# A change to a kernel

A Trainium2 kernel in raw Bass. Each change is traced through the code before it is run; then its result is given, and at the end why.

## The inputs

From the reference program:

~~~python
D_MODEL = 1024
BATCH = 1
SEQ = 2048
DEPTH = 1
CHUNK = 64
MIX_WIDTH = D_MODEL
SSM_WIDTH = MIX_WIDTH // 2
POOL_WIDTH = MIX_WIDTH - SSM_WIDTH
SSM_GROUP = 16
SSM_GROUPS = SSM_WIDTH // SSM_GROUP
SSM_STATE = 64
POOL_WINDOWS = (2, 4, 8, 16)
POOL_GROUPS = len(POOL_WINDOWS)
POOL_GROUP_WIDTH = POOL_WIDTH // POOL_GROUPS
D_FF = ((8 * D_MODEL // 3 + 255) // 256) * 256
CONV_WIDTH = 3
N_MOD = 6
EPS = 1e-6
DT_MIN = 1e-3
DT_MAX = 1e-1
kernel_name = "hymba_s5_pool_convffn_block"
_drawn_inputs = setup_inputs
def setup_inputs(seed: int = 0) -> dict:
    key = jax.random.key(seed)
    ks = jax.random.split(key, 32)
    def nrm(k, shape, scale):
        return jax.random.normal(k, shape, jnp.float32) * scale
    L = DEPTH
    G, P, H = SSM_GROUPS, SSM_STATE, SSM_GROUP
    n_idx = jnp.arange(P, dtype=jnp.float32)
    return {
        "x": nrm(ks[0], (BATCH, SEQ, D_MODEL), 1.0),
        "c": nrm(ks[1], (BATCH, D_MODEL), 1.0),
        "w_ada": nrm(ks[2], (L, D_MODEL, N_MOD * D_MODEL), D_MODEL ** -0.5),
        "b_ada": nrm(ks[3], (L, N_MOD * D_MODEL), 0.02),
        "g_norm_mix": 1.0 + nrm(ks[4], (L, D_MODEL), 0.02),
        "w_in": nrm(ks[5], (L, D_MODEL, MIX_WIDTH), D_MODEL ** -0.5),
        "ssm_lam_re": -0.5 + nrm(ks[6], (L, G, P), 0.01),
        "ssm_lam_im": math.pi * n_idx + nrm(ks[7], (L, G, P), 0.01),
        "ssm_log_dt": jax.random.uniform(ks[8], (L, G), jnp.float32,
                                         math.log(DT_MIN), math.log(DT_MAX)),
        "ssm_b_re": nrm(ks[9], (L, G, P, H), (2 * H) ** -0.5),
        "ssm_b_im": nrm(ks[10], (L, G, P, H), (2 * H) ** -0.5),
        "ssm_c_re": nrm(ks[11], (L, G, H, P), (2 * P) ** -0.5 * 4.0),
        "ssm_c_im": nrm(ks[12], (L, G, H, P), (2 * P) ** -0.5 * 4.0),
        "ssm_d": nrm(ks[13], (L, SSM_WIDTH), 1.0),
        "w_glu": nrm(ks[14], (L, SSM_WIDTH, 2 * SSM_WIDTH), SSM_WIDTH ** -0.5),
        "b_glu": nrm(ks[15], (L, 2 * SSM_WIDTH), 0.02),
        "w_pool": nrm(ks[16], (L, POOL_GROUPS, POOL_GROUP_WIDTH, POOL_GROUP_WIDTH),
                      POOL_GROUP_WIDTH ** -0.5),
        "b_pool": nrm(ks[17], (L, POOL_GROUPS, POOL_GROUP_WIDTH), 0.02),
        "pool_scale": 1.0 + nrm(ks[18], (L, POOL_WIDTH), 0.1),
        "w_out": nrm(ks[19], (L, MIX_WIDTH, D_MODEL), MIX_WIDTH ** -0.5),
        "g_norm_ffn": 1.0 + nrm(ks[20], (L, D_MODEL), 0.02),
        "w_up": nrm(ks[21], (L, D_MODEL, 2 * D_FF), D_MODEL ** -0.5),
        "w_conv": nrm(ks[22], (L, CONV_WIDTH, D_FF), CONV_WIDTH ** -0.5),
        "b_conv": nrm(ks[23], (L, D_FF), 0.02),
        "w_down": nrm(ks[24], (L, D_FF, D_MODEL), D_FF ** -0.5),
        "g_norm_final": 1.0 + nrm(ks[25], (D_MODEL,), 0.02),
    }
def setup_inputs(seed=0):
    import zlib
    import numpy as np
    out = dict(_drawn_inputs(seed))
    spreads = {}
    factors = {'g_norm_mix': 6.071,
     'ssm_lam_re': 8.0,
     'b_glu': 8.0,
     'b_pool': 7.339,
     'g_norm_ffn': 4.52,
     'b_conv': 7.508,
     'g_norm_final': 2.798}
    for name, (base, spread) in spreads.items():
        noise = np.random.default_rng([zlib.crc32(name.encode()), seed]).standard_normal(out[name].shape)
        drawn = base * np.exp(spread * noise) if base else spread * noise
        out[name] = __import__('jax').numpy.asarray(drawn.astype(out[name].dtype))
    for name, factor in factors.items():
        out[name] = (out[name] * factor).astype(out[name].dtype)
    return out
~~~

## The kernel

This version passes the check below. Parts that the changes do not touch are left out, as marked.

~~~python
import math
from contextlib import ExitStack
import numpy as np
import concourse.bass as bass
from concourse import mybir
F32 = mybir.dt.float32
F32R = mybir.dt.float32r
BF16 = mybir.dt.bfloat16
I32 = mybir.dt.int32
ALU = mybir.AluOpType
ACT = mybir.ActivationFunctionType
P = 128
D = 1024
SEQ = 2048
KD = D // P
SSM_W = 512
POOL_W = 512
G, H, NS = 32, 16, 64
CH = 8
# ... lines 20 to 27 left out
TB = 512
NB = SEQ // TB
TA = 256
TF = 1024
# ... lines 32 to 38 left out
class Chain:
    def __init__(self, eng, sem):
        self.eng, self.sem, self.n = eng, sem, 0
    def link(self, ins):
        self.n += 1
        ins.then_inc(self.sem, 1)
        self.eng.wait_ge(self.sem, self.n)
    def done(self, ins, sem, n):
        ins.then_inc(sem, 1)
        self.eng.wait_ge(sem, n)
# ... lines 49 to 51 left out
    def at(self, name, kib, shape, dtype=F32):
        size = int(np.prod(shape[1:])) * (2 if dtype == BF16 else 4)
        assert kib * 1024 + size <= SBUF_BYTES, name
        return self.nc.alloc_sbuf_tensor_at(name, list(shape), dtype, offset=self.base + int(kib * 1024))
# ... lines 56 to 60 left out
def prepare(nc, S, I):
    m = S.map
    ps = S.ps
    sem = S.sem
    ctx = ExitStack()
    kern = m.at("kern", 3, [H, G, P])
    zpad = m.at("zpad", 19, [H, G, 112])
    b_in = [m.at(f"b_in{i}", 59.25 + 2 * i, [P, G, H]) for i in range(2)]
    c_rows = m.at("c_rows", 63.25, [P, 2, 4, 2 * NS])
    c_t = m.at("c_t", 67.25, [P, 2, G, H])
    t5 = [m.at(f"t5_{i}", 71.25 + 2 * i, [P, G, H]) for i in range(2)]
    lam_rows = m.at("lam_rows", 75.25, [G, 2, 2 * NS])
    x9 = m.at("x9", 77.25, [P, 9, G])
# ... lines 74 to 83 stand in the diff
    dt = m.at("dt", 87.5, [P, G])
    ex = [m.at(f"exp_t{i}", 88 + 1.0 * i, [P, 8 * G]) for i in range(4)]
    exi = m.at("exp_i", 92, [P, 8 * G], I32)
# ... lines 87 to 91 left out
    ls = m.at("ls", 100, [P, 8, G])
    wre = m.at("wre", 101, [P, 8, G])
    wim = m.at("wim", 102, [P, 8, G])
# ... lines 95 to 140 stand in the diff
        for i, name in enumerate(("ssm_lam_re", "ssm_lam_im")):
            for dup in range(2):
                d(lam_rows[:, i, dup * NS:(dup + 1) * NS], I[name][0]).then_inc(ld_small, 16)
        d(dt[:], I["ssm_log_dt"][0:1, :].to_broadcast([P, G])).then_inc(ld_small, 16)
        for i, name in enumerate(("ssm_b_re", "ssm_b_im")):
            for dup in range(2):
                d(b_in[i][dup * NS:(dup + 1) * NS], I[name][0].rearrange("g p h -> p g h")).then_inc(ld_small, 16)
        for i, name in enumerate(("ssm_c_re", "ssm_c_im")):
            for dup in range(2):
# ... lines 150 to 157 stand in the diff
        nc.scalar.activation(sn[:], ang[:], ACT.Sin).then_inc(sin_ready, 1)
        nc.scalar.activation(cs[:], ang[:], ACT.Sin, scale=0.5).then_inc(sin_ready, 1)
        for i in range(2):
            act.wait_ge(ct_ready, 4 * (i + 1))
# ... lines 162 to 181 stand in the diff
        act.wait_ge(it_copied, NQ)
# ... lines 183 to 189 stand in the diff
        act.wait_ge(kr_done, 1)
        d(S.kpad[:, :, 112:240].rearrange("g h n -> h g n"), kern[:]).then_inc(S.kpad_st, 16)
    @block.gpsimd
    def _(pool):
        ch = Chain(pool, pch)
        nc.gpsimd.memset(S.ones[:], 1.0).then_inc(id_ready, 1)
        nc.gpsimd.memset(zpad[:], 0.0).then_inc(zp_ready, 1)
        ch.link(nc.gpsimd.memset(S.ident[:], 0.0))
        ch.link(nc.gpsimd.memset(S.swap[:], 0.0))
        nc.gpsimd.affine_select(out=S.ident[:], in_=S.ident[:], compare_op=ALU.not_equal, fill=1.0, base=0,
                                pattern=[[-1, P]], channel_multiplier=1).then_inc(id_ready, 1)
        ch.link(nc.gpsimd.affine_select(out=S.swap[:], in_=S.swap[:], compare_op=ALU.not_equal, fill=1.0, base=-NS,
# ... lines 202 to 207 stand in the diff
        L = ch.link
        V = nc.vector
        TT, TS, STT = V.tensor_tensor, V.tensor_scalar, V.scalar_tensor_tensor
        def expf(out, x, n):
            t, k, r, p = (e[:, 0:n] for e in ex)
            L(TS(x, x, 88.0, -87.0, ALU.min, ALU.max))
            L(TS(t, x, 1.0 / math.log(2.0), ROUND, ALU.mult, ALU.add))
            L(TS(k, t, -ROUND, None, ALU.add))
            L(STT(r, k, -LN2_PARTS[0], x, ALU.mult, ALU.add))
            L(STT(r, k, -LN2_PARTS[1], r, ALU.mult, ALU.add))
            L(TS(p, r, 1.0 / 5040, None, ALU.mult))
            for c in (720, 120, 24, 6, 2, 1):
                L(STT(p, p, 1.0 / c, r, ALU.add, ALU.mult))
            L(TS(t, k, 127.0, 8388608.0, ALU.add, ALU.mult))
            L(V.tensor_copy(exi[:, 0:n], t))
            L(STT(out, p, 1.0, exi[:, 0:n].bitcast(F32), ALU.add, ALU.mult))
        dve.wait_ge(ld_small, 16 * 14)
# ... lines 225 to 252 left out
        L(TS(sm[2][:], lc[:, 0], -1.0, None, ALU.add))
        L(TT(sm[3][:], sm[2][:], lre, ALU.mult))
        L(TT(sm[4][:], ls[:, 0], lim, ALU.mult))
        L(TT(sm[3][:], sm[3][:], sm[4][:], ALU.add))
        L(TT(wre[:, 0], sm[3][:], sm[1][:], ALU.mult))
# ... lines 258 to 261 left out
        wr0 = wre[:, 0:1, :].to_broadcast([P, 7, G])
        wi0 = wim[:, 0:1, :].to_broadcast([P, 7, G])
# ... lines 264 to 266 left out
        L(TT(wre[:, 1:8], a, b, ALU.subtract))
        L(TT(a, lc[:, 0:7], wi0, ALU.mult))
        L(TT(b, ls[:, 0:7], wr0, ALU.mult))
        L(TT(wim[:, 1:8], a, b, ALU.add))
        re, im = slice(0, NS), slice(NS, P)
# ... lines 272 to 278 stand in the diff
        TS(y9[im, 1:9], lc[im], -1.0, None, ALU.mult)
        V.memset(x9[re, 0], 1.0)
# ... lines 281 to 302 stand in the diff
        TT(kern[:, :, 0:H], kern[:, :, 0:H], ekern[:], ALU.add).then_inc(kr_done, 1)
    @block.tensor
    def _(pe):
        T = nc.tensor
        pe.wait_ge(id_ready, 3)
        pe.wait_ge(ld_small, 16 * 14)
        for i in range(2):
            T.transpose(ps[0][:, i * G:(i + 1) * G], lam_rows[:, i, :], S.ident[0:G, 0:G]).then_inc(lamt, 1)
# ... lines 311 to 337 stand in the diff
            if q >= 2:
                pe.wait_ge(it_copied, q - 1)
# ... lines 340 to 346 stand in the diff
                pe.wait_ge(kr_copied, q - 1)
            for g in range(4 * q, 4 * q + 4):
                T.matmul(ps[2 + q % 2][0:H, (g % 4) * P:(g % 4 + 1) * P], it[:, g, CH - 1, :],
                         cl[:, g, 0:8, :].rearrange("p t h -> p (t h)"), start=True, stop=True).then_inc(kr, 1)
    ctx.close()
def rstd_steps(nc, link, out, ss, tmp, half_root):
    V = nc.vector
    m, r = tmp
    link(V.tensor_scalar(m, ss, 1.0 / D, EPS, ALU.mult, ALU.add))
    link(V.reciprocal(r, m))
    half_root(out, r)
    link(V.tensor_tensor(r, out, out, ALU.mult))
    link(V.tensor_tensor(r, r, m, ALU.mult))
    link(V.tensor_scalar(r, r, -0.5, 1.5, ALU.mult, ALU.add))
    link(V.tensor_tensor(out, out, r, ALU.mult))
def project(nc, S, I):
    m, ps, sem = S.map, S.ps, S.sem
# ... lines 364 to 366 left out
    xb, wraw, ld_x, ld_w = S.xb, S.wraw, S.ld_x, S.ld_w
# ... lines 368 to 377 left out
    whi, wlo_u, wlo_p = sem("a_whi"), sem("a_wlou"), sem("a_wlop")
    sq, root_in, root = sem("a_sq"), sem("a_root_in"), sem("a_root")
    xn, tr, hi, fu, lo, mm_u, mm_p, ev_u, ev_p = (sem("a_" + n) for n in ("xn", "tr", "hi", "full", "lo", "mmu", "mmp", "ev_u", "ev_p"))
    u_st = [sem("a_ust0"), sem("a_ust1")]
    dch, pch = sem("a_dch"), sem("a_pch")
    block = ctx.enter_context(nc.Block())
    @block.sync
    def _(sp):
        for k in range(2, KD):
            sp.wait_ge(whi, k - 1)
            sp.wait_ge(wlo_u, k - 1)
            sp.wait_ge(wlo_p, k - 1)
            sp.dma_start(wraw[k % 2][:], S.w_in[:, k, :]).then_inc(ld_w[k % 2], 16)
        for b in range(NBA):
            if b + 2 < NBA:
                sp.wait_ge(tr, KD * (b + 1))
                sp.dma_start(xb[b % 2][:], S.x_v[b + 2]).then_inc(ld_x[b % 2], 16)
            for j in range(NJ):
                n = NJ * b + j
                sp.wait_ge(ev_u, n + 1)
                sp.dma_start(S.u[n * P:(n + 1) * P, :], usb[n % 2][:]).then_inc(u_st[n % 2], 16)
        for i in range(2):
            sp.wait_ge(u_st[i], 16 * NBA * NJ // 2)
    @block.scalar
    def _(act):
# ... lines 403 to 411 left out
        def weights(k):
            act.wait_ge(ld_w[k % 2], 16 * (k // 2 + 1))
            nc.scalar.copy(wh[:, k], wraw[k % 2][:]).then_inc(whi, 1)
        def high(b, k):
# ... lines 416 to 419 left out
            nc.scalar.activation(full[k % 2][:], ps[k % 2][:, 0:TA], ACT.Identity, bias=S.b1[:, k:k + 1],
                                 scale=S.a1[:, k:k + 1]).then_inc(fu, 1)
        def evac(b):
            for j in range(NJ):
# ... lines 424 to 427 left out
                nc.scalar.copy(usb[n % 2][:], ps[2 + j][:]).then_inc(ev_u, 1)
# ... lines 429 to 439 left out
    def _(pool):
        ch = Chain(pool, pch)
        L = ch.link
        Q = nc.gpsimd
        TT = Q.tensor_tensor
        for k in range(KD):
            pool.wait_ge(whi, k + 1)
            TT(wl[:, k, SSM_W:], wraw[k % 2][:, SSM_W:], wh[:, k, SSM_W:].bitcast(F32), ALU.subtract).then_inc(wlo_p, 1)
        ec, es, cs, sn = S.ec, S.es, S.cs, S.sn
        pool.wait_ge(S.mats_st, 32)
        L(Q.tensor_copy(ec[:, :, 0], cs[:, 7]))
        L(Q.tensor_copy(es[:, :, 0], sn[:, 7]))
        w = 1
        for lev in range(7):
            for a in range(0, w, ET):
                n = min(ET, w - a)
                src, dst, t = slice(a, a + n), slice(w + a, w + a + n), et[:, :, 0:n]
                cw = cs[:, 7 + lev, :].unsqueeze(2).to_broadcast([P, G, n])
                sw = sn[:, 7 + lev, :].unsqueeze(2).to_broadcast([P, G, n])
                L(TT(ec[:, :, dst], ec[:, :, src], cw, ALU.mult))
                L(TT(t, es[:, :, src], sw, ALU.mult))
                L(TT(ec[:, :, dst], ec[:, :, dst], t, ALU.subtract))
                L(TT(es[:, :, dst], es[:, :, src], cw, ALU.mult))
                L(TT(t, ec[:, :, src], sw, ALU.mult))
                L(TT(es[:, :, dst], es[:, :, dst], t, ALU.add))
            w *= 2
    @block.vector
    def _(dve):
        V = nc.vector
        ch = Chain(dve, dch)
# ... lines 470 to 507 left out
    def _(pe):
        T = nc.tensor
# ... lines 510 to 549 left out
def scan(nc, S, I):
    m, ps, sem = S.map, S.ps, S.sem
# ... lines 552 to 555 left out
    im = m.at("s_i", 87, [P, G, P])
# ... lines 557 to 571 left out
    ld_m, ld_u, u_q, tr_u, ut_c, s_mm, s_c, s_j, m_used, z_ready, j2, x_ready, y_mm, y_act, y_tr, y_c = (
        sem("s_" + n) for n in ("ld_m", "ld_u", "u_q", "tr_u", "ut_c", "smm", "sc", "sj", "m_used", "z_ready", "j2",
                                "x_ready", "y_mm", "y_act", "y_tr", "y_c"))
    dch, pch, count, inv_count = sem("s_dch"), sem("s_pch"), sem("s_count"), sem("s_inv")
    u_v = S.u.rearrange("(h c t) n -> h c t n", h=2, t=CH)
    block = ctx.enter_context(nc.Block())
    @block.sync
    def _(sp):
        sp.dma_start(us[:], u_v[0]).then_inc(ld_u, 16)
        sp.wait_ge(S.mats_st, 32)
        sp.dma_start(im[:].rearrange("p g n -> p (g n)"), S.mats[:, 0, :]).then_inc(ld_m, 16)
        sp.dma_start(om[:].rearrange("p g n -> p (g n)"), S.mats[:, 1, :]).then_inc(ld_m, 16)
        sp.wait_ge(S.kpad_st, 32)
        for s in range(CH):
            o = (CH - 1 - s) * H
            sp.dma_start(tm[s * H:(s + 1) * H], S.kpad[:, :, o:o + P].rearrange("g h n -> h g n")).then_inc(ld_m, 16)
        sp.wait_ge(tr_u, NQ)
        sp.dma_start(us[:], u_v[1]).then_inc(ld_u, 16)
# ... lines 590 to 601 left out
    def _(pe):
        T = nc.tensor
# ... lines 604 to 618 left out
        def swap(i):
# ... lines 620 to 622 left out
            T.matmul(ps[2][:], S.swap[:], ss[:], start=True, stop=True).then_inc(s_j, 1)
        def swap_back(i):
# ... lines 625 to 627 left out
            T.matmul(ps[3][:], S.swap[:], zz[i % 2][:].rearrange("p g n -> p (g n)"), start=True, stop=True).then_inc(j2, 1)
# ... lines 629 to 651 left out
    def _(act):
        def gather(i):
# ... lines 654 to 659 left out
            nc.scalar.copy(uq[:], us[:, :, c:c + QG * H].rearrange("p t (g h) -> p g t h", g=QG)).then_inc(u_q, 1)
        def flipped(i):
# ... lines 662 to 664 left out
            nc.scalar.copy(ut[i % 4][:], ps[0][:]).then_inc(ut_c, 1)
            if i + 1 < NQ2:
                gather(i + 1)
        def entered(i):
# ... lines 669 to 671 left out
            nc.scalar.copy(ss[:], ps[1][:]).then_inc(s_c, 1)
# ... lines 673 to 682 left out
        def back(i):
# ... lines 684 to 686 left out
            for r in range(2):
                act.wait_ge(y_tr, i - 1 + r + 1)
                dst = S.yt[:, q // 2, half * HALF:(half + 1) * HALF].rearrange("p (c t) -> p t c", t=CH)
                nc.scalar.copy(dst[:, 4 * r:4 * r + 4, :], ps[6 + r][:].rearrange("p (t c) -> p t c", t=4)).then_inc(y_c, 1)
# ... lines 691 to 693 left out
    def _(dve):
        V = nc.vector
        ch = Chain(dve, dch)
        L = ch.link
        TT = V.tensor_tensor
# ... lines 699 to 702 left out
        def scan_item(i):
# ... lines 704 to 711 left out
            V.tensor_tensor(zf, zf, bf, ALU.add).then_inc(m_used, 1)
# ... lines 713 to 718 left out
        def turn_on(i):
# ... lines 720 to 729 left out
            V.tensor_copy(carry[:, gs].unsqueeze(2), x[:, :, NCH:NCH + 1]).then_inc(x_ready, 1)
# ... lines 731 to 738 left out
    def _(pool):
        ch = Chain(pool, pch)
        L = ch.link
        Q = nc.gpsimd
        L(Q.iota(ri[:], [[1, HALO]], base=1, channel_multiplier=0))
        L(Q.tensor_copy(rt[:], ri[:]))
        for w in range(4):
            Q.tensor_scalar(rc[:, w], rt[:], float(WINDOWS[w]), None, ALU.min).then_inc(count, 1)
        pool.wait_ge(inv_count, 1)
        for w, win in enumerate(WINDOWS):
            for half in (1, 0):
                o = half * HALF
                cur, sh, n = S.pt[:, w, o:o + HALO + HALF], 1, 0
                while sh < win:
                    nxt, lo = pl[n % 2], 2 * sh - 1
                    L(Q.tensor_tensor(nxt[:, lo:], cur[:, lo:], cur[:, lo - sh:HALO + HALF - sh], ALU.add))
                    cur, sh, n = nxt[:], sh * 2, n + 1
                if half == 0:
                    L(Q.tensor_tensor(rt[:], cur[:, HALO:2 * HALO], rc[:, w], ALU.mult))
                L(Q.tensor_scalar(cur[:, HALO:], cur[:, HALO:], 1.0 / win, None, ALU.mult))
                if half == 0:
                    L(Q.tensor_copy(cur[:, HALO:2 * HALO], rt[:]))
                L(Q.tensor_tensor(S.pt[:, w, o + HALO:o + HALO + HALF], cur[:, HALO:],
                                  S.pt[:, w, o + HALO:o + HALO + HALF], ALU.subtract))
    ctx.close()
def mix(nc, S, I):
    m, ps, sem = S.map, S.ps, S.sem
# ... lines 766 to 768 left out
    S.oh = m.at("m_oh", 67.25, [P, KM, D], F32R)
    S.ol = m.at("m_ol", 99.25, [P, KM, D], F32R)
    gh = m.at("m_gh", 131.25, [P, KG, 2 * SSM_W], F32R)
    gl = m.at("m_gl", 147.25, [P, KG, 2 * SSM_W], F32R)
    yhh = m.at("m_yh", 163.25, [P, KG, TB], F32R)
    yhl = m.at("m_yl", 171.25, [P, KG, TB], F32R)
    raw = [m.at(f"m_raw{i}", 179.25 + 4 * i, [P, D]) for i in range(2)]
# ... lines 776 to 784 stand in the diff
        return (gh, gl, n) if n < KG else (S.oh, S.ol, n - KG)
    @block.sync
    def _(sp):
        wg = I["w_glu"][0].rearrange("(k p) n -> p k n", p=P)
        wo = I["w_out"][0].rearrange("(k p) n -> p k n", p=P)
        for n in range(NW):
            if n >= 2:
                sp.wait_ge(whi, n - 1)
                sp.wait_ge(wlo, n - 1)
            sp.dma_start(raw[n % 2][:], wg[:, n] if n < KG else wo[:, n - KG]).then_inc(ld_g[n % 2], 16)
            if n == 1:
                sp.dma_start(wp[:], I["w_pool"][0].rearrange("g c d -> c g d")).then_inc(ld_s, 16)
# ... lines 797 to 802 stand in the diff
        n = 0
        def weight(n):
            h, _, k = wraw(n)
            act.wait_ge(ld_g[n % 2], 16 * (n // 2 + 1))
            nc.scalar.copy(h[:, k], raw[n % 2][:]).then_inc(whi, 1)
        for n in range(KG):
            weight(n)
        for b in range(NB):
            if b:
                act.wait_ge(mm, 8 * b)
            nc.scalar.copy(yhh[:], S.yt[:, :, b * TB:(b + 1) * TB]).then_inc(yhi, 1)
            for t in range(4):
                i = 4 * b + t
                act.wait_ge(mm, 8 * b + 2 * t + 2)
                if i >= 2:
                    act.wait_ge(ys, i - 1)
                nc.scalar.activation(sig[i % 2][:], ps[2 * (i % 2) + 1][:], ACT.Sigmoid, bias=col[:, 4 + t:5 + t]).then_inc(sg, 1)
            for n in range(KG + 2 * b, KG + 2 * b + 2):
                weight(n)
    @block.vector
    def _(dve):
        V = nc.vector
        dve.wait_ge(ld_s, 64)
        def weight(n):
# ... lines 827 to 832 stand in the diff
            bs = slice(b * TB, (b + 1) * TB)
            dve.wait_ge(yhi, b + 1)
            V.tensor_tensor(yhl[:], S.yt[:, :, bs], yhh[:].bitcast(F32), ALU.subtract).then_inc(ylo, 1)
            dve.wait_ge(ylo, b + 1)
            for w in range(4):
                i = 4 * b + w
                dve.wait_ge(pmm, i + 1)
                V.tensor_scalar(S.pt[:, w, HALO + b * TB:HALO + (b + 1) * TB], ps[4 + i % 2][:], col[:, 8 + w:9 + w],
                                col[:, 12 + w:13 + w], ALU.add, ALU.mult).then_inc(pev, 1)
            for t in range(4):
                i = 4 * b + t
# ... lines 844 to 855 stand in the diff
                if i >= 2:
                    pe.wait_ge(pev, i - 1)
                T.matmul(ps[4 + i % 2][:], wp[:, w], S.pt[:, w, HALO + b * TB:HALO + (b + 1) * TB], start=True,
                         stop=True).then_inc(pmm, 1)
            pe.wait_ge(wlo, KG)
# ... lines 861 to 866 stand in the diff
                    for k in range(KG):
# ... lines 868 to 873 stand in the diff
    m, ps, sem = S.map, S.ps, S.sem
    ctx = ExitStack()
    NT = TF // P
    NO = 2 * NT
# ... lines 878 to 881 left out
    acc = m.at("f_acc", 67.25, [P, NT, D])
# ... lines 883 to 886 left out
    slot = [m.at(f"f_slot{i}", 131.25 + 4 * i, [P, D]) for i in range(3)]
    mh = [m.at(f"o_mh{i}", 159.25 + 8 * i, [P, KM, P], F32R) for i in range(2)]
    ml = [m.at(f"o_ml{i}", 163.25 + 8 * i, [P, KM, P], F32R) for i in range(2)]
    xt = [m.at(f"o_x{i}", 175.25 + 4 * i, [P, D]) for i in range(2)]
    xg = m.at("o_xg", 183.25, [P, D])
    gb = m.at("o_gate", 187.25, [P, D])
# ... lines 893 to 908 left out
    ld_b, ld_x, x_st, h_st = sem("o_ldb"), [sem("o_ldx0"), sem("o_ldx1")], [sem("o_xst0"), sem("o_xst1")], sem("o_hst")
    mhi, mlo, om, xg_r, x1r, sq, root_in, root, xnr, tr, hta, htb = (
        sem("o_" + n) for n in ("mhi", "mlo", "mm", "xg", "x1", "sq", "ri", "ro", "xn", "tr", "hta", "htb"))
    ld_cw, cwt, cw_ok, dch = sem("f_ldcw"), sem("f_cwt"), sem("f_cwok"), sem("f_dch")
    ld_s = [sem(f"f_ld{i}") for i in range(3)]
    h2hi, h2lo, uhi, ulo, dhi, dlo, upg, upv, gev, chn, cvd, hal, sil, prod, vhi, vlo, dmm, dad = (
        sem("f_" + n) for n in ("h2hi", "h2lo", "uhi", "ulo", "dhi", "dlo", "upg", "upv", "gev", "chn", "cvd", "hal",
                                "sil", "prod", "vhi", "vlo", "dmm", "dad"))
    ld_g, ld_r, gated, t1, sq2, root_in2, root2, oo_r, o_st = (
        sem("z_" + n) for n in ("ldg", "ldr", "gated", "t1", "sq", "ri", "ro", "oo", "ost"))
    w_up = I["w_up"][0].rearrange("(p k) n -> p k n", k=KD)
    w_dn = I["w_down"][0]
    V, A, T, Q = nc.vector, nc.scalar, nc.tensor, nc.gpsimd
# ... lines 922 to 924 left out
    block = ctx.enter_context(nc.Block())
    def tail_dmas(sp, pas):
# ... lines 927 to 933 left out
        def store_o(t):
            n = pas * NT + t
            sp.wait_ge(oo_r, n + 1)
            sp.dma_start(I["out"][0, n * P:(n + 1) * P, :], acc[:, t]).then_inc(o_st, 16)
# ... lines 938 to 943 left out
    def _(sp):
        for i in range(3):
            sp.dma_start(crow[i * NF:(i + 1) * NF, :], I["w_conv"][0, i].rearrange("(j p) -> j p", p=P)).then_inc(ld_cw, 16)
        sp.dma_start(crow[3 * NF:4 * NF, :], I["b_conv"][0].rearrange("(j p) -> j p", p=P)).then_inc(ld_cw, 16)
        sp.dma_start(gb[:], S.gates[0:1, :].to_broadcast([P, D])).then_inc(ld_b, 16)
        def load_x(n):
# ... lines 950 to 952 left out
            sp.dma_start(xt[n % 2][:], I["x"][0, n * P:(n + 1) * P, :]).then_inc(ld_x[n % 2], 16)
# ... lines 954 to 979 left out
        for pas in range(NP):
# ... lines 981 to 1010 left out
            if pas == 0:
# ... lines 1012 to 1016 left out
                sp.dma_start(gt[:], S.gates[1:2, :].to_broadcast([P, D])).then_inc(ld_g, 16)
                sp.dma_start(gf[:], I["g_norm_final"].rearrange("(a d) -> a d", a=1).to_broadcast([P, D])).then_inc(ld_g, 16)
# ... lines 1019 to 1022 left out
        sp.wait_ge(o_st, 16 * NT * NP)
    @block.scalar
    def _(act):
        def split(n):
            if n >= 2:
                act.wait_ge(om, 2 * (n - 1))
            A.copy(mh[n % 2][:, 0:4], S.yt[:, :, n * P:(n + 1) * P]).then_inc(mhi, 1)
            A.copy(mh[n % 2][:, 4:8], S.pt[:, :, HALO + n * P:HALO + (n + 1) * P]).then_inc(mhi, 1)
# ... lines 1031 to 1050 left out
        def up_high(pas, j, b, guard):
            for part in (1, 0):
# ... lines 1053 to 1056 left out
                A.copy(uh[b][:, part].rearrange("p k n -> p (k n)"), slot[i][:]).then_inc(uhi, 1)
        def down_high(pas, j, b, guard):
# ... lines 1059 to 1061 left out
            A.copy(dh[b][:], slot[2][:]).then_inc(dhi, 1)
        def hidden(pas, j, b, guard):
            J = pas * NF + j
            for t in range(2):
# ... lines 1066 to 1069 left out
                A.copy(gs[:, 2 + t * 512:2 + (t + 1) * 512], ps[t][:]).then_inc(gev, 1)
# ... lines 1071 to 1073 left out
            for t in range(2):
                act.wait_ge(prod, 2 * J + t + 1)
                A.copy(ah[b][:, t * 512:(t + 1) * 512], full[t][:]).then_inc(vhi, 1)
        def tail(pas, g):
            for t in range(4 * g, 4 * g + 4):
# ... lines 1079 to 1082 left out
                A.activation(gs[:, 0:D], acc[:, t], ACT.Square, accum_out=st[:, 0, t:t + 1]).then_inc(sq2, 1)
            act.wait_ge(root_in2, 2 * pas + g + 1)
            A.activation(st[:, 1, 4 * g:4 * g + 4], st[:, 3, 4 * g:4 * g + 4], ACT.Sqrt).then_inc(root2, 1)
        for pas in range(NP):
            if pas == 0:
                act.wait_ge(mlo, 2 * NM)
            for k in range(KD):
# ... lines 1090 to 1093 left out
                A.copy(h2h[:, k], slot[i][:]).then_inc(h2hi, 1)
# ... lines 1095 to 1116 left out
    def _(pool):
        for n in range(NM):
            for part, src in ((0, S.yt[:, :, n * P:(n + 1) * P]), (1, S.pt[:, :, HALO + n * P:HALO + (n + 1) * P])):
                c = slice(4 * part, 4 * part + 4)
                pool.wait_ge(mhi, 2 * n + part + 1)
                Q.tensor_tensor(ml[n % 2][:, c], src, mh[n % 2][:, c].bitcast(F32), ALU.subtract).then_inc(mlo, 1)
        def up_low(pas, j, b):
            for part in (1, 0):
                pool.wait_ge(uhi, 2 * (pas * NF + j) + (1 if part else 2))
                Q.tensor_tensor(ul[b][:, part].rearrange("p k n -> p (k n)"), slot[1 - part][:],
                                uh[b][:, part].rearrange("p k n -> p (k n)").bitcast(F32), ALU.subtract).then_inc(ulo, 1)
        def down_low(pas, j, b):
            pool.wait_ge(dhi, pas * NF + j + 1)
            Q.tensor_tensor(dl[b][:], slot[2][:], dh[b][:].bitcast(F32), ALU.subtract).then_inc(dlo, 1)
        for pas in range(NP):
            for k in range(KD):
                pool.wait_ge(h2hi, pas * KD + k + 1)
                Q.tensor_tensor(h2l[:, k], slot[k % 3][:], h2h[:, k].bitcast(F32), ALU.subtract).then_inc(h2lo, 1)
            up_low(pas, 0, 0)
            up_low(pas, 1, 1)
            down_low(pas, 0, 0)
            with pool.Fori(1, NF // 2) as it:
                up_low(pas, 2 * it, 0)
                down_low(pas, 2 * it - 1, 1)
                up_low(pas, 2 * it + 1, 1)
                down_low(pas, 2 * it, 0)
            down_low(pas, NF - 1, 1)
    @block.vector
    def _(dve):
        ch = Chain(dve, dch)
# ... lines 1147 to 1149 left out
        dve.wait_ge(ld_b, 16)
        def residual(n):
            dve.wait_ge(ld_x[n % 2], 16 * (n // 2 + 1))
            for r in range(2):
# ... lines 1154 to 1158 left out
                V.tensor_tensor(xt[n % 2][:, rs], xg[:, rs], xt[n % 2][:, rs], ALU.add).then_inc(x1r, 1)
# ... lines 1160 to 1182 left out
        def adds(pas, j, first=False):
            for i in range(NO):
# ... lines 1185 to 1189 left out
                else:
                    V.tensor_tensor(c, ps[4 + i % 4][:], c, ALU.add).then_inc(dad, 1)
        def hidden(pas, j, b):
            J = pas * NF + j
            V.tensor_copy(cj[b][:].unsqueeze(2), cw[:, :, bass.ds(j, 1)])
            V.tensor_copy(gs[:, 0:2], halo[:, bass.ds(j, 1), :]).then_inc(chn, 1)
            dve.wait_ge(chn, 5 * J + 1)
            for t in range(2):
# ... lines 1198 to 1201 left out
                V.scalar_tensor_tensor(cv[t][:], gs[:, o + 1:o + 513], cj[b][:, 1:2], cv[t][:], ALU.mult, ALU.add).then_inc(chn, 1)
                dve.wait_ge(chn, 5 * J + 3 + 2 * t)
                V.scalar_tensor_tensor(cv[t][:], gs[:, o + 2:o + 514], cj[b][:, 2:3], cv[t][:], ALU.mult, ALU.add).then_inc(cvd, 1)
            V.tensor_copy(halo[:, bass.ds(j, 1), :], gs[:, TF:TF + 2]).then_inc(hal, 1)
# ... lines 1206 to 1213 left out
        def tail(pas, g):
            for t in range(4 * g, 4 * g + 4):
                n = pas * NT + t
                if t == 0 and pas == 0:
                    dve.wait_ge(ld_g, 32)
# ... lines 1219 to 1221 left out
                V.tensor_tensor(acc[:, t], acc[:, t], xr[t % 2][:], ALU.add).then_inc(t1, 1)
            dve.wait_ge(sq2, pas * NT + 4 * g + 4)
# ... lines 1224 to 1230 left out
        for pas in range(NP):
# ... lines 1232 to 1234 left out
            if pas:
                tail(pas - 1, 1)
                dve.wait_ge(o_st, 16 * NT * pas)
# ... lines 1238 to 1248 left out
    def _(pe):
        pe.wait_ge(ld_cw, 64)
        T.transpose(ps[6][:, 0:4 * NF], crow[:], S.ident[0:4 * NF, 0:4 * NF]).then_inc(cwt, 1)
# ... lines 1252 to 1276 left out
        def up(pas, j, b, first):
            J = pas * NF + j
            for part, out, done, free in ((1, 0, upg, gev), (0, 2, upv, prod)):
                pe.wait_ge(ulo, 2 * J + (1 if part else 2))
                for t in range(2):
# ... lines 1282 to 1289 left out
                    last.then_inc(done, 1)
# ... lines 1291 to 1300 left out
        for pas in range(NP):
# ... lines 1302 to 1307 left out
            with pe.Fori(1, NF // 2) as it:
                up(pas, 2 * it, 0, False)
                down(pas, 2 * it - 1, 1, False)
                up(pas, 2 * it + 1, 1, False)
                down(pas, 2 * it, 0, False)
# ... lines 1313 to 1316 left out
def build(nc, I, debug=None):
    S = Shared()
    base = (nc.sbuf_base + 63) // 64 * 64
    slab = nc.alloc_sbuf_tensor("slab", [P, (SBUF_BYTES + 64) // 4], F32)
    S.map = Place(nc, base)
    ctx = ExitStack()
    S.sem = lambda name: ctx.enter_context(nc.semaphore(name))
    S.ps = [nc.alloc_psum_tensor(f"bank{i}", [P, 512], F32) for i in range(8)]
    at = S.map.at
    S.ident = at("ident", 0, [P, P])
    S.swap = at("swap", 0.5, [P, P])
# ... lines 1328 to 1333 stand in the diff
    def dram(name, shape):
        if debug is not None and name in debug:
            return debug[name]
        return nc.dram_tensor(name, list(shape), F32).ap()
    S.u = dram("u_scratch", (SEQ, SSM_W))
    S.x1 = dram("x1_scratch", (SEQ, D))
    S.kpad = dram("kpad", (G, H, 240))
# ... lines 1341 to 1346 stand in the diff
    S.wraw = [at(f"a_wraw{i}", 51.25 + 4 * i, [P, D]) for i in range(2)]
    S.ld_x, S.ld_w = [S.sem("a_ld_x0"), S.sem("a_ld_x1")], [S.sem("a_ld_w0"), S.sem("a_ld_w1")]
    S.mats_st, S.kpad_st = S.sem("mats_stored"), S.sem("kpad_stored")
    S.w_in = I["w_in"][0].rearrange("(p k) n -> p k n", k=KD)
    S.x_v = I["x"][0].rearrange("(b j p) d -> b p j d", p=P, j=TA // P)
    prepare(nc, S, I)
    project(nc, S, I)
    scan(nc, S, I)
    mix(nc, S, I)
    ffn(nc, S, I)
    ctx.close()
_INS = ["x", "c", "w_ada", "b_ada", "g_norm_mix", "w_in", "ssm_lam_re", "ssm_lam_im", "ssm_log_dt", "ssm_b_re",
        "ssm_b_im", "ssm_c_re", "ssm_c_im", "ssm_d", "w_glu", "b_glu", "w_pool", "b_pool", "pool_scale", "w_out",
        "g_norm_ffn", "w_up", "w_conv", "b_conv", "w_down", "g_norm_final"]
# ... lines 1361 to 1375 left out
~~~

## The check

Each version is built for the chip and then run in the instruction-level simulator with its race detector on. The run must end, and the outputs must be finite and agree with the reference within bounds. A version can fail by a data race, a semaphore race, a deadlock, NaN or inf, wrong values, a read of memory that it has not written, or a refusal by the build. The simulator fills memory that was never written with NaN and refuses most reads of bytes that still belong to an earlier tile.

## Change 1, to the kernel above

~~~diff
--- before.py
+++ after.py
@@ -74,10 +74,8 @@
     y9 = m.at("y9", 78.5, [P, 9, G])
     x8 = m.at("x8", 79.75, [P, 8, G])
     y8 = m.at("y8", 80.75, [P, 8, G])
-    gcol = m.at("norm_g", 81.75, [P, 2 * KD])
+    gcol = m.at("norm_g", 81.75, [P, KD])
     csb = m.at("c_in", 82, [P, KD])
-    csl = m.at("c_silu", 82.25, [P, KD])
-    acol = m.at("ada_col", 82.5, [P, 4 * KD])
     d_t = m.at("d_t", 82.75, [H, G])
     sn, cs = S.sn, S.cs
     lam = m.at("lam", 87, [P, 2, G])
@@ -95,46 +93,36 @@
     sm = [m.at(f"sm{i}", 103 + 0.25 * i, [P, G]) for i in range(8)]
     tw = [m.at(f"tw{i}", 105 + 1.0 * i, [P, 8, G]) for i in range(2)]
     ekern = m.at("ekern", 107, [H, G, H])
+    t5p = [m.at(f"t5p_{i}", 109 + 2 * i, [P, G, H]) for i in range(2)]
     isb = m.at("isb", 119, [P, G, P])
     cl = m.at("cl", 135, [P, G, 9, H])
     wt = [m.at(f"ada_w{i}", 153 + 8 * i, [P, 2048]) for i in range(2)]
     brow = m.at("ada_brow", 169, [1, 2048])
     arow = m.at("ada_row", 177, [1, 2048])
     it = m.at("it", 185, [P, G, CH, H])
+    csl = S.csl
     ld_c, ld_small, ld_w, ld_g = sem("p_ld_c"), sem("p_ld_small"), [sem("p_ld_w0"), sem("p_ld_w1")], sem("p_ld_g")
     c_ready, w_used = sem("p_c_ready"), sem("p_w_used")
     dch, pch, ach = sem("p_dch"), sem("p_pch"), sem("p_ach")
     id_ready, lamt, ct_ready, ang_ready, sin_ready = sem("p_id"), sem("p_lamt"), sem("p_ct"), sem("p_ang"), sem("p_sin")
     ct_copied, it_ready, itt, it_copied = sem("p_ctc"), sem("p_it"), sem("p_itt"), sem("p_itc")
     kr, kr_copied, kr_done, cl_ready = sem("p_kr"), sem("p_krc"), sem("p_krd"), sem("p_cl")
-    row_out, row_st, col_mm, col_out, zp_ready = (sem("p_" + n) for n in ("row", "rowst", "colmm", "colout", "zp"))
+    row_out, col_mm, zp_ready, xy_ready = (sem("p_" + n) for n in ("row", "colmm", "zp", "xy"))
     ld_b = sem("p_ldb")
-    COLS = ((0, 1), (1,), (0,))
     w_ada = I["w_ada"][0].rearrange("(p k) n -> p k n", k=KD)
     block = ctx.enter_context(nc.Block())
     @block.sync
     def _(sp):
         sp.dma_start(csb[:], I["c"][0].rearrange("(p k) -> p k", k=KD)).then_inc(ld_c, 16)
-        n = 0
-        for sec in range(3):
-            if sec:
-                sp.wait_ge(w_used, KD * sec)
-            sp.dma_start(brow[:], I["b_ada"][0:1, sec * 2048:(sec + 1) * 2048]).then_inc(ld_b, 16)
-            if sec == 2:
-                sp.wait_ge(row_out, 2)
-                sp.dma_start(S.gates[0:1, :], arow[0:1, 0:D]).then_inc(row_st, 16)
-            for k in range(KD):
-                if n >= 2:
-                    sp.wait_ge(w_used, n - 1)
-                sp.dma_start(wt[n % 2][:], w_ada[:, k, sec * 2048:(sec + 1) * 2048]).then_inc(ld_w[n % 2], 16)
-                n += 1
-        sp.wait_ge(row_out, 3)
-        sp.dma_start(S.gates[1:2, :], arow[0:1, D:2 * D]).then_inc(row_st, 16)
+        sp.dma_start(brow[:], I["b_ada"][0:1, 0:2048]).then_inc(ld_b, 16)
+        for k in range(KD):
+            if k >= 2:
+                sp.wait_ge(w_used, k - 1)
+            sp.dma_start(wt[k % 2][:], w_ada[:, k, 0:2048]).then_inc(ld_w[k % 2], 16)
         for b in range(2):
             sp.dma_start(S.xb[b][:], S.x_v[b]).then_inc(S.ld_x[b], 16)
         for k in range(2):
             sp.dma_start(S.wraw[k][:], S.w_in[:, k, :]).then_inc(S.ld_w[k], 16)
-        sp.wait_ge(row_st, 32)
     @block.scalar
     def _(act):
         d = act.dma_start
@@ -150,8 +138,8 @@
                 d(c_rows[:, i, :, dup * NS:(dup + 1) * NS],
                   I[name][0].rearrange("(a g) h p -> (g h) a p", a=4)).then_inc(ld_small, 16)
         d(d_t[:], I["ssm_d"][0].rearrange("(g h) -> h g", h=H), allow_slow_non_contiguous=True).then_inc(ld_small, 16)
-        d(gcol[:, 0:KD], I["g_norm_mix"][0].rearrange("(p k) -> p k", k=KD)).then_inc(ld_g, 16)
-        d(gcol[:, KD:2 * KD], I["g_norm_ffn"][0].rearrange("(p k) -> p k", k=KD)).then_inc(ld_g, 16)
+        d(gcol[:], I["g_norm_mix"][0].rearrange("(p k) -> p k", k=KD)).then_inc(ld_g, 16)
+        d(S.g_ffn[:], I["g_norm_ffn"][0].rearrange("(p k) -> p k", k=KD)).then_inc(ld_g, 16)
         act.wait_ge(ld_c, 16)
         nc.scalar.activation(csl[:], csb[:], ACT.Silu).then_inc(c_ready, 1)
         act.wait_ge(ang_ready, 1)
@@ -162,20 +150,10 @@
             nc.scalar.copy(c_t[:, i].rearrange("p g h -> p (g h)"), ps[1 + i][:]).then_inc(ct_copied, 1)
         act.wait_ge(zp_ready, 1)
         d(S.kpad[:, :, 0:112].rearrange("g h n -> h g n"), zpad[:]).then_inc(S.kpad_st, 16)
-        def section(sec):
-            act.wait_ge(w_used, KD * (sec + 1))
-            if sec:
-                act.wait_ge(col_mm, sec)
-            if sec == 2:
-                act.wait_ge(row_st, 16)
-            for i in range(4):
-                last = nc.scalar.copy(arow[0:1, i * 512:(i + 1) * 512], ps[4 + i][0:1, :])
-            last.then_inc(row_out, 1)
-            act.wait_ge(col_mm, sec + 1)
-            o, n = (0, 2, 3)[sec] * KD, len(COLS[sec]) * KD
-            nc.scalar.copy(acol[:, o:o + n], ps[4][:, 0:n]).then_inc(col_out, 1)
-        section(0)
-        section(1)
+        act.wait_ge(w_used, KD)
+        for i in range(4):
+            last = nc.scalar.copy(arow[0:1, i * 512:(i + 1) * 512], ps[4 + i][0:1, :])
+        last.then_inc(row_out, 1)
         for q in range(NQ):
             act.wait_ge(itt, 4 * (q + 1))
             nc.scalar.copy(isb[:, 4 * q:4 * q + 4, :].rearrange("p g n -> p (g n)"), ps[q % 2][:]).then_inc(it_copied, 1)
@@ -183,7 +161,6 @@
         d(S.mats[:, 0, :], isb[:].rearrange("p g n -> p (g n)")).then_inc(S.mats_st, 16)
         act.wait_ge(cl_ready, 9)
         d(S.mats[:, 1, :].rearrange("p (g n) -> p g n", g=G), cl[:, :, 1:9, :].rearrange("p g t h -> p g (t h)")).then_inc(S.mats_st, 16)
-        section(2)
         for q in range(NQ):
             act.wait_ge(kr, 4 * (q + 1))
             nc.scalar.copy(kern[:, 4 * q:4 * q + 4, :].rearrange("p g n -> p (g n)"), ps[2 + q % 2][0:H, :]).then_inc(kr_copied, 1)
@@ -202,6 +179,14 @@
                                         pattern=[[-1, P]], channel_multiplier=1))
         nc.gpsimd.affine_select(out=S.swap[:], in_=S.swap[:], compare_op=ALU.not_equal, fill=-1.0, base=NS,
                                 pattern=[[-1, P]], channel_multiplier=1).then_inc(id_ready, 1)
+        TT = nc.gpsimd.tensor_tensor
+        pool.wait_ge(ld_small, 16 * 14)
+        pool.wait_ge(xy_ready, 1)
+        for s in range(CH):
+            k = CH - 1 - s
+            ch.link(TT(t5p[0][:], b_in[0][:], x8[:, k, :].unsqueeze(2).to_broadcast([P, G, H]), ALU.mult))
+            ch.link(TT(t5p[1][:], b_in[1][:], y8[:, k, :].unsqueeze(2).to_broadcast([P, G, H]), ALU.mult))
+            ch.done(TT(it[:, :, s, :], t5p[0][:], t5p[1][:], ALU.add), it_ready, s + 1)
     @block.vector
     def _(dve):
         ch = Chain(dve, dch)
@@ -272,7 +257,7 @@
         V.tensor_copy(x8[re], wre[re])
         V.tensor_copy(x8[im], wim[im])
         TS(y8[re], wim[re], -1.0, None, ALU.mult)
-        V.tensor_copy(y8[im], wre[im])
+        V.tensor_copy(y8[im], wre[im]).then_inc(xy_ready, 1)
         V.tensor_copy(x9[re, 1:9], lc[re])
         TS(x9[im, 1:9], ls[im], -1.0, None, ALU.mult)
         TS(y9[re, 1:9], ls[re], -1.0, None, ALU.mult)
@@ -281,22 +266,15 @@
         V.memset(x9[im, 0], 0.0)
         V.memset(y9[re, 0], 0.0)
         L(V.memset(y9[im, 0], -1.0))
-        for s in range(CH):
-            k = CH - 1 - s
-            L(TT(t5[0][:], b_in[0][:], x8[:, k, :].unsqueeze(2).to_broadcast([P, G, H]), ALU.mult))
-            L(TT(t5[1][:], b_in[1][:], y8[:, k, :].unsqueeze(2).to_broadcast([P, G, H]), ALU.mult))
-            ch.done(TT(it[:, :, s, :], t5[0][:], t5[1][:], ALU.add), it_ready, s + 1)
         dve.wait_ge(ct_copied, 2)
         for tau in range(9):
             L(TT(t5[0][:], c_t[:, 0], x9[:, tau, :].unsqueeze(2).to_broadcast([P, G, H]), ALU.mult))
             L(TT(t5[1][:], c_t[:, 1], y9[:, tau, :].unsqueeze(2).to_broadcast([P, G, H]), ALU.mult))
             ch.done(TT(cl[:, :, tau, :], t5[0][:], t5[1][:], ALU.add), cl_ready, tau + 1)
         dve.wait_ge(ld_g, 32)
-        dve.wait_ge(col_out, 3)
-        V.tensor_copy(S.b1[:], acol[:, 0:KD])
-        STT(S.a1[:], acol[:, KD:2 * KD], 1.0, gcol[:, 0:KD], ALU.add, ALU.mult)
-        V.tensor_copy(S.b2[:], acol[:, 2 * KD:3 * KD])
-        L(STT(S.a2[:], acol[:, 3 * KD:4 * KD], 1.0, gcol[:, KD:2 * KD], ALU.add, ALU.mult))
+        dve.wait_ge(col_mm, 1)
+        V.tensor_copy(S.b1[:], ps[4][:, 0:KD])
+        STT(S.a1[:], ps[4][:, KD:2 * KD], 1.0, gcol[:], ALU.add, ALU.mult)
         dve.wait_ge(kr_copied, NQ)
         L(TT(ekern[:], S.ident[0:H, 0:H].unsqueeze(1).to_broadcast([H, G, H]),
              d_t[:].unsqueeze(2).to_broadcast([H, G, H]), ALU.mult))
@@ -311,27 +289,19 @@
         for i in range(2):
             for a in range(4):
                 T.transpose(ps[1 + i][:, a * P:(a + 1) * P], c_rows[:, i, a, :], S.ident[:]).then_inc(ct_ready, 1)
-        def section(sec):
-            pe.wait_ge(ld_b, 16 * (sec + 1))
-            if sec:
-                pe.wait_ge(col_out, sec)
+        pe.wait_ge(c_ready, 1)
+        pe.wait_ge(ld_b, 16)
+        for i in range(4):
+            T.matmul(ps[4 + i][0:1, :], S.ones[0:1, 0:1], brow[0:1, i * 512:(i + 1) * 512], start=True, stop=False)
+        for k in range(KD):
+            pe.wait_ge(ld_w[k % 2], 16 * (k // 2 + 1))
             for i in range(4):
-                T.matmul(ps[4 + i][0:1, :], S.ones[0:1, 0:1], brow[0:1, i * 512:(i + 1) * 512], start=True, stop=False)
-            for k in range(KD):
-                n = KD * sec + k
-                pe.wait_ge(ld_w[n % 2], 16 * (n // 2 + 1))
-                for i in range(4):
-                    last = T.matmul(ps[4 + i][0:1, :], csl[:, k:k + 1], wt[n % 2][:, i * 512:(i + 1) * 512], start=False, stop=k == KD - 1)
-                last.then_inc(w_used, 1)
-            pe.wait_ge(row_out, sec + 1)
-            for j, v in enumerate(COLS[sec]):
-                for k in range(KD):
-                    last = T.matmul(ps[4][:, j * KD + k:j * KD + k + 1], arow[0:1, bass.ds(v * D + k, P, step=KD)],
-                                    S.ones[0:1, 0:1], start=True, stop=True)
-            last.then_inc(col_mm, 1)
-        pe.wait_ge(c_ready, 1)
-        section(0)
-        section(1)
+                last = T.matmul(ps[4 + i][0:1, :], csl[:, k:k + 1], wt[k % 2][:, i * 512:(i + 1) * 512], start=False, stop=k == KD - 1)
+            last.then_inc(w_used, 1)
+        pe.wait_ge(row_out, 1)
+        for k in range(2 * KD):
+            last = T.matmul(ps[4][:, k:k + 1], arow[0:1, bass.ds(k // KD * D + k % KD, P, step=KD)], S.ones[0:1, 0:1], start=True, stop=True)
+        last.then_inc(col_mm, 1)
         pe.wait_ge(ct_copied, 2)
         pe.wait_ge(it_ready, CH)
         for q in range(NQ):
@@ -340,7 +310,6 @@
             for g in range(4 * q, 4 * q + 4):
                 T.transpose(ps[q % 2][:, (g % 4) * P:(g % 4 + 1) * P], it[:, g].rearrange("p s h -> p (s h)"),
                             S.ident[:]).then_inc(itt, 1)
-        section(2)
         pe.wait_ge(cl_ready, 9)
         for q in range(NQ):
             if q >= 2:
@@ -776,9 +745,15 @@
     sig = [m.at(f"m_sig{i}", 187.25 + 2 * i, [P, TB]) for i in range(2)]
     wp = m.at("m_wp", 191.25, [P, 4, P])
     col = m.at("m_col", 193.25, [P, 16])
+    wt = [m.at(f"m_ada{i}", 193.375 + 4 * i, [P, D]) for i in range(2)]
+    ada = m.at("m_ada_sum", 201.375, [P, D])
+    VECS = (3, 4, 2, 5)
+    NT = KD + 1
     ld_g, ld_s = [sem("m_ld0"), sem("m_ld1")], sem("m_lds")
     whi, wlo, yhi, ylo, mm, sg, ys, pmm, pev = (sem("m_" + n) for n in ("whi", "wlo", "yhi", "ylo", "mm", "sg", "ys", "pmm", "pev"))
     NW = KG + KM
+    ld_a = [sem("m_lda0"), sem("m_lda1")]
+    a_used, a_sum, a_out, g_st = sem("m_aused"), sem("m_asum"), sem("m_aout"), sem("m_gst")
     ctxb = ExitStack()
     block = ctxb.enter_context(nc.Block())
     def wraw(n):
@@ -797,6 +772,22 @@
                 sp.dma_start(col[:, 0:8], I["b_glu"][0].rearrange("(k p) -> p k", p=P), allow_slow_non_contiguous=True).then_inc(ld_s, 16)
                 sp.dma_start(col[:, 8:12], I["b_pool"][0].rearrange("g d -> d g"), allow_slow_non_contiguous=True).then_inc(ld_s, 16)
                 sp.dma_start(col[:, 12:16], I["pool_scale"][0].rearrange("(g d) -> d g", g=4), allow_slow_non_contiguous=True).then_inc(ld_s, 16)
+    @block.gpsimd
+    def _(pool):
+        w_ada = I["w_ada"][0].rearrange("(p k) n -> p k n", k=KD)
+        for v, vec in enumerate(VECS):
+            for k in range(NT):
+                n = v * NT + k
+                if n >= 2:
+                    pool.wait_ge(a_used, n - 1)
+                if k < KD:
+                    pool.dma_start(wt[n % 2][:], w_ada[:, k, vec * D:(vec + 1) * D]).then_inc(ld_a[n % 2], 16)
+                else:
+                    pool.dma_start(wt[n % 2][0:1, :], I["b_ada"][0:1, vec * D:(vec + 1) * D]).then_inc(ld_a[n % 2], 16)
+            if v >= 2:
+                pool.wait_ge(a_out, v + 1)
+                pool.dma_start(S.gates[v - 2:v - 1, :], ada[0:1, :]).then_inc(g_st, 16)
+        pool.wait_ge(g_st, 32)
     @block.scalar
     def _(act):
         act.wait_ge(ld_s, 64)
@@ -827,6 +818,29 @@
             h, l, k = wraw(n)
             dve.wait_ge(whi, n + 1)
             V.tensor_tensor(l[:, k], raw[n % 2][:], h[:, k].bitcast(F32), ALU.subtract).then_inc(wlo, 1)
+        def ada_tile(n):
+            v, k = divmod(n, NT)
+            dve.wait_ge(ld_a[n % 2], 16 * (n // 2 + 1))
+            if k == 0:
+                if v == 3:
+                    dve.wait_ge(g_st, 16)
+                ins = V.tensor_scalar(ada[:], wt[n % 2][:], S.csl[:, 0:1], None, ALU.mult)
+            elif k < KD:
+                ins = V.scalar_tensor_tensor(ada[:], wt[n % 2][:], S.csl[:, k:k + 1], ada[:], ALU.mult, ALU.add)
+            else:
+                ins = V.tensor_tensor(ada[0:1, :], ada[0:1, :], wt[n % 2][0:1, :], ALU.add)
+            ins.then_inc(a_used, 1)
+            dve.wait_ge(a_used, n + 1)
+        def ada_out(v):
+            dve.wait_ge(a_sum, v + 1)
+            if v == 0:
+                last = V.tensor_copy(S.b2[:], ps[6][:, 0:KD])
+            elif v == 1:
+                last = V.scalar_tensor_tensor(S.a2[:], ps[6][:, 0:KD], 1.0, S.g_ffn[:], ALU.add, ALU.mult)
+            else:
+                V.tensor_copy(ada[0:1, 0:512], ps[6][0:1, :])
+                last = V.tensor_copy(ada[0:1, 512:D], ps[7][0:1, :])
+            last.then_inc(a_out, 1)
         for n in range(KG):
             weight(n)
         for b in range(NB):
@@ -844,12 +858,26 @@
                 dve.wait_ge(sg, i + 1)
                 V.scalar_tensor_tensor(S.yt[:, t, bs], ps[2 * (i % 2)][:], col[:, t:t + 1], sig[i % 2][:], ALU.add,
                                        ALU.mult).then_inc(ys, 1)
+                for n in range(b * NT + (t * NT + 3) // 4, b * NT + ((t + 1) * NT + 3) // 4):
+                    ada_tile(n)
+            ada_out(b)
             for n in range(KG + 2 * b, KG + 2 * b + 2):
                 weight(n)
     @block.tensor
     def _(pe):
         T = nc.tensor
         pe.wait_ge(ld_s, 64)
+        def ada_sum(v):
+            pe.wait_ge(a_used, NT * (v + 1))
+            if v:
+                pe.wait_ge(a_out, v)
+            if v < 2:
+                for k in range(KD):
+                    last = T.matmul(ps[6][:, k:k + 1], ada[:, bass.ds(k, P, step=KD)], S.ones[:, 0:1], start=True, stop=True)
+            else:
+                for r in range(2):
+                    last = T.matmul(ps[6 + r][0:1, :], S.ones[:, 0:1], ada[:, r * 512:(r + 1) * 512], start=True, stop=True)
+            last.then_inc(a_sum, 1)
         for b in range(NB):
             for w in range(4):
                 i = 4 * b + w
@@ -861,6 +889,8 @@
             pe.wait_ge(ylo, b + 1)
             for t in range(4):
                 i = 4 * b + t
+                if b and t == 0:
+                    ada_sum(b - 1)
                 if i >= 2:
                     pe.wait_ge(ys, i - 1)
                 for part in range(2):
@@ -868,6 +898,7 @@
                         c = slice(part * SSM_W + t * P, part * SSM_W + (t + 1) * P)
                         last = three(nc, ps[2 * (i % 2) + part][:], gh[:, k, c], gl[:, k, c], yhh[:, k], yhl[:, k], k == 0, k == KG - 1)
                     last.then_inc(mm, 1)
+        ada_sum(NB - 1)
     ctxb.close()
     ctx.close()
 def ffn(nc, S, I):
@@ -1328,6 +1359,7 @@
     S.ones = at("ones", 1, [P, P])
     S.a1, S.b1, S.a2, S.b2 = (at(n, 1.5 + 0.0625 * i, [P, KD]) for i, n in enumerate(("a1", "b1", "a2", "b2")))
     S.rad8 = at("rad8", 2, [P, G])
+    S.csl, S.g_ffn = at("c_silu", 2.25, [P, KD]), at("g_ffn", 2.3125, [P, KD])
     S.pt = at("pt", 3, [P, 4, HALO + SEQ])
     S.yt = at("yt", 35.25, [P, 4, SEQ])
     kind = "ExternalOutput" if debug else None
@@ -1341,6 +1373,7 @@
     S.mats = dram("mats", (P, 2, G * P))
     S.gates = dram("gates", (2, D))
     S.h2 = dram("h2_scratch", (P, KD, SEQ))
+    assert NB == 4
     S.sn, S.cs = (at(n, 83.25 + 1.75 * i, [P, NM, G]) for i, n in enumerate(("sn", "cs")))
     S.ec, S.es = (at(n, 119 + 16 * i, [P, G, NCH]) for i, n in enumerate(("s_cos", "s_sin")))
     S.xb = [at(f"a_x{i}", 35.25 + 8 * i, [P, TA // P, D]) for i in range(2)]
~~~

### Trace

1. Hunks in order.
- `prepare` buffers: `gcol` halves; local `csl` and `acol` go; `t5p` arrives at 109 and 111 KiB; `csl` becomes `S.csl`.
- `prepare` semaphores: `row_st` and `col_out` go; `xy_ready` arrives.
- `prepare` sync: one section of `w_ada` instead of three; the `S.gates` stores go.
- `prepare` scalar: `section` shrinks to one row copy from banks 4 to 7; `g_norm_ffn` loads into `S.g_ffn`.
- `prepare` gpsimd: now builds `it`, after `xy_ready`.
- `prepare` vector: `it` leaves; `S.b1` and `S.a1` read `ps[4]` directly; `S.a2` and `S.b2` leave.
- `prepare` tensor: one section.
- `mix` buffers: two `wt` tiles, `ada`; semaphores `ld_a` (two), `a_used`, `a_sum`, `a_out`, `g_st`.
- `mix` gpsimd: new block for 36 loads and two gate stores.
- `mix` vector: `ada_tile`, `ada_out`; `mix` tensor: `ada_sum` on banks 6 and 7.
- `build`: `S.csl`, `S.g_ffn`, `assert NB == 4`.

2. Space in `prepare`. `ekern` holds 32·16·4 = 2048 bytes per partition from 107, ending at 109. `t5p` covers 109 to 113, and `isb` begins at 119. No overlap. In `build`, `rad8` ends at 2.125, `S.csl` covers 2.25 to 2.28125, `S.g_ffn` 2.3125 to 2.34375, and `S.pt` begins at 3.

3. Does `xy_ready` cover all of `x8` and `y8`? Four unlinked vector instructions write the halves, and only `V.tensor_copy(y8[im], wre[im]).then_inc(xy_ready, 1)` signals. The Trainium skill's page on TensorE calls the VectorE queue strict FIFO, and the increment sits on the last of the four, an engine instruction, so it fires on that one's completion. The earlier three precede it on the same in-order engine. Their sources `wre` and `wim` were written under `L`. The DVE writes nothing further to `x8` or `y8` in the printed lines.

4. The Pool loop. s = 0: k = 7, two linked products into `t5p`, then the sum into `it[:, :, 0, :]`, with `ch.done` waiting for `it_ready` 1. s = 4: k = 3, wait 5. s = 7: k = 0, wait 8. Each trip waits for the sum before overwriting `t5p`, so the eight Pool cores hold no stale value. `b_in` is covered by `ld_small` 224. PE waits for `it_ready` CH = 8, the count reached. All operands are SBUF, legal for GpSimd.

5. Removed waits in `prepare`. `col_out` ordered the evacuation of `ps[4]` before the next section; only one section remains, and the later transposes and kernels use banks 0 to 3. DVE waits for `col_mm` 1, attached to the last column matmul. `S.a1` takes `ps[4]` and `gcol`: one PSUM tensor input. The unlinked `S.b1` and `S.a1` are followed on the same queue by `L(TT(ekern[:], ...))`. The row copies end with `row_out` 1 and PE waits for it before writing `ps[4]` columns. Sync: k = 2 waits for `w_used` 1, k = 7 for 6; scalar waits for 8. Counts agree.

6. Do `S.gates`, `S.a2` and `S.b2` still arrive before `ffn`? They are now produced in `mix`, whose block closes before `ffn`; Pool ends with `g_st` 32. Their use in `project` or `scan` would be in omitted lines; none shows.

7. Space in `mix`. `col` ends at 193.3125. `wt` runs 193.375 to 201.375, `ada` to 205.375 KiB, which is 210304 bytes. The value of `SBUF_BYTES` is on an omitted line. The Trainium skill's SBUF page gives about 208 KiB usable, 212992 bytes, leaving 2688 before `base`. No refusal can be derived from the printed lines.

8. `mix` loads. n = 2 waits for `a_used` 1, which frees `wt[0]`; n = 17 waits for 16; n = 35 waits for 34. DVE waits `ld_a[n % 2]` at 16·(n//2+1), and tile n's load cannot be in flight with tile n-2's, so each slot's semaphore counts one DMA at a time. Row sharing: with NT = 9, b = 0 takes tiles 0–2, 3–4, 5–6, 7–8, nine in all.

9. Question: can `ada_out(b)` be reached and passed? In the vector loop it stands after the `t` loop of trip b, and begins `dve.wait_ge(a_sum, v + 1)`. For b = 0 DVE stops until `a_sum` is 1. Only `ada_sum` increments `a_sum`, and PE calls `ada_sum(b - 1)` under `if b and t == 0`, so `ada_sum(0)` belongs to PE's trip b = 1.

10. What must PE pass before that call? In trip 1, w runs with i = 4, 5, 6, 7 and `pe.wait_ge(pev, i - 1)`: thresholds 3, 4, 5, 6. DVE's trip 0 has supplied `pev` 4. i = 6 needs `pev` 5, which comes from `V.tensor_scalar(S.pt[...])...then_inc(pev, 1)` in DVE's trip 1, behind `ada_out(0)`. PE stops there.

11. Could another path release it? Past the pool matmuls PE would also meet `pe.wait_ge(ylo, b + 1)`, that is 2. The second `ylo` increment is DVE's `yhl` subtraction of trip 1, also behind `ada_out(0)`. Both waits stand ahead of the `t` loop that contains `ada_sum(0)`. Scalar and Pool never increment `a_sum`, `pev` or `ylo`. DVE waits for PE and PE for DVE, at fixed positions in their streams, whatever the timing.

12. Remaining places. `ada_sum(NB - 1)` after PE's loop pairs with `ada_out(3)` without a cycle, since no wait of a later trip stands ahead of it on PE. The gate store of v = 2 waits for `a_out` 3, and tile 27 waits for `g_st` 16, orderly if reached. `ps[6]` and `ps[7]` are not used by the printed `mix` matmuls, which take banks 0 to 5. The `ps[6]` columns each use `start=True` and are not accumulated.

13. Weighing. `prepare` closes on its counts, and the space question has no printed line showing a refusal. The cycle in `mix` between `a_sum` 1 and `pev` 5 (and `ylo` 2) is met on every schedule. The forecast is that the kernel runs through `prepare`, `project` and `scan` and hangs in `mix` after the first block of tokens.

Verdict before the run: it deadlocks (chance of passing: 2 in 100).

### Result

The version deadlocked.

~~~text
DeadlockException: Deadlock detected!
simulate(): machine quiescent with 17 timeline(s) still parked — deadlock:
  Core 0: DVE waits for PE, PE waits for DVE.
  The program has branches, so an instruction said to be still to come may never run.
  Core 0: DVE is stuck at I-4778 (TensorCopy, kernel.py:837): m_asum (Sem188) is 0 and must be >= 1. PE I-5069 (Matmult, kernel.py:876) would add 1, but comes 10 instructions after I-5056, where PE is stuck; 3 more instructions would add to it.
  Core 0: PE is stuck at I-5056 (Matmult, kernel.py:886): m_pev (Sem184) is 4 and must be >= 5. DVE I-4787 (TensorScalarPtr, kernel.py:854) would add 1, but comes 5 instructions after I-4778, where DVE is stuck; 11 more instructions would add to it.
  Core 0: PL is stuck at I-4586 (DMACopy, kernel.py:784): m_aused (Sem187) is 9 and must be >= 10. DVE I-4797 (TensorScalarPtr, kernel.py:827) would add 1, but comes 10 instr
~~~

## Trying a fix

Steps 9 to 11 found it: DVE at `m_asum` 0, needing 1, is `ada_out(0)`; PE at `m_pev` 4, needing 5, is its second trip. The repair must place `ada_sum(b)` before any wait of PE's next trip.

~~~diff
--- before.py
+++ after.py
@@ -890,6 +890,4 @@
             for t in range(4):
                 i = 4 * b + t
-                if b and t == 0:
-                    ada_sum(b - 1)
                 if i >= 2:
                     pe.wait_ge(ys, i - 1)
@@ -899,5 +897,5 @@
                         last = three(nc, ps[2 * (i % 2) + part][:], gh[:, k, c], gl[:, k, c], yhh[:, k], yhl[:, k], k == 0, k == KG - 1)
                     last.then_inc(mm, 1)
-        ada_sum(NB - 1)
+            ada_sum(b)
     ctxb.close()
     ctx.close()
~~~

PE now ends trip b with `ada_sum(b)`. Its `a_used` 9(b+1) needs only matmuls already issued, and its `a_out` b comes from the previous DVE trip, so `ada_out(b)` is released. DVE overwrites `ada` only after `a_sum`, and Pool's `a_out` 3 and DVE's `g_st` 16 follow in order. The remaining risk is a fault hidden behind the hang: the sums' values, a race in the gate stores, or an omitted reader of `S.a2` or `S.b2`. None shows in the printed lines. Chance of passing: 88 in 100.

The patched version passed the check.

The run confirms that the patch cures the cycle; the version was not run on a chip. PE now waits for `a_used` 9(b+1) before the next pool matmuls. That count needs more than matmuls: DVE's tiles also wait for Pool's loads, and tile 27 for `g_st` 16, but of PE's own work only matmuls already issued are needed. "must place `ada_sum(b)` before any wait" is too strong: trip 0 supplies `pev` 3 and 4, so before 5 suffices, as does the start of the next trip.

## Why change 1 failed

The deciding rule comes from the code: each engine meets its own waits in program order. Before the change, the printed waits of DVE in a `mix` trip asked PE for work of that same trip. The Trainium skill's page on debugging hangs lists an unsatisfiable set of semaphore waits as a cause, so a chip would hang too, likely ending in a timeout (not run).

The trace in hindsight. The forecast was right. Step 9 found the late call, and step 10 decided it with the thresholds; the message prints the same stuck values. Step 11 named `ylo` 2 as a further wait in the same cycle, and the patched version frees both.

Step 7 rested on the left-out value of `SBUF_BYTES` and said so. The run settles that doubt, since the program was built and simulated as far as `mix`. The deadlock left step 12's later trips unrun; the patched version ran them and passed, with the last `ada_sum` moved inside PE's loop.

To carry over. When a consumer on one engine waits for work of another engine, as here for work placed in a later loop trip, list every wait that the other engine meets before that work, and check that none needs, directly or through a third engine, an increment standing behind the consumer's own wait.
